# Modulated transformer block: feed-forward, gated delta-rule and convolution mixer, feed-forward

A Trainium2 kernel in Tile, and a series of changes to it. Each change is traced through the code, then its result is given.

The kernel carries an activation `h` of 128 partitions, 8 feature tiles and 512 tokens through a feed-forward, a two-branch mixer and a second feed-forward, each fed by a normalised and modulated copy `u`. `ada` streams modulation weights by DMA and VectorE reduces each tile to one column of `part`, from which `modulation` and `mod_scale` form `mod` and `ga`. Operands are split into a float32r high part and a remainder, and `product_steps` adds three TensorE matmuls per feature tile in PSUM. The eight PSUM banks are three `acc`, two `ch` and one each of `o`, `kq` and `tp`; the starting loop fills all eight with the first up-projections. Semaphores are generated from the recorded reads and writes, and a slot passes to its next tile only after the last access to the tile before it.

## The inputs

The reference program's inputs, by name, type and shape:

~~~text
x: float32 [1, 512, 1024]
c: float32 [1, 1024]
w_ada: float32 [1, 1024, 9216]
b_ada: float32 [1, 9216]
norm_ffn1: float32 [1, 1024]
w_ffn1_up: float32 [1, 1024, 5632]
w_ffn1_down: float32 [1, 2816, 1024]
norm_mix: float32 [1, 1024]
w_in: float32 [1, 1024, 7712]
conv_a: float32 [1, 3, 512]
conv_dn: float32 [1, 5, 3072]
a_log_fwd: float32 [1, 8]
dt_bias_fwd: float32 [1, 8]
a_log_bwd: float32 [1, 8]
dt_bias_bwd: float32 [1, 8]
dn_norm: float32 [1, 128]
w_a_out: float32 [1, 512, 1024]
w_b_out: float32 [1, 1024, 1024]
w_out: float32 [1, 1024, 1024]
norm_ffn2: float32 [1, 1024]
w_ffn2_up: float32 [1, 1024, 5632]
w_ffn2_down: float32 [1, 2816, 1024]
norm_final: float32 [1024]
~~~

## The kernel

This version passes the check below. Parts that the changes do not touch are left out, as marked.

~~~python
from contextlib import ExitStack
import concourse.bass as bass
import concourse.tile as tile
from concourse import mybir
from concourse._compat import with_exitstack
F32 = mybir.dt.float32
F32R = mybir.dt.float32r
I32 = mybir.dt.int32
ACT = mybir.ActivationFunctionType
ALU = mybir.AluOpType
AX = mybir.AxisListType
PSUM = bass.MemoryType.PSUM
DRAM = bass.MemoryType.DRAM
P = 128
T = 512
D = 1024
KT = D // P
FF = 2816
FT = FF // P
NC = T // P
H = 8
EPS = 1e-6
WOFF = 600
SL, NL, RAW, ZB, CP, FLB = 5, 5, 3, 1, 6, 2
RAW0, WF0 = 5, 3
E8 = 8
HP = 300
ACC, TP, CH = 3, 1, 2
A1, M1 = 50, 18
GROUPS = ((0, 1, 2), (3, 4, 5), (6, 7))
WT = 2
EMIT = """
# ... lines 33 to 37 left out
m a s5 y s7 a p6 s7 g p7 s6 m s6 s7*2 b5 m s7 s4 m b5 p7 m p7 a m a p6 m s3 i2 m s7*3 p6
""".split()
EMIT = [t for x in EMIT for t in [x.split("*")[0]] * int((x + "*1").split("*")[1])]
@with_exitstack
# ... lines 42 to 64 left out
):
    nc = tc.nc
    pe, act, dve, pool = nc.tensor, nc.scalar, nc.vector, nc.gpsimd
    def open_pool(stack, name, bufs=1, **kw):
        if "space" not in kw:
            kw["reuse_waits"] = "tile"
        return stack.enter_context(tc.tile_pool(name=name, bufs=bufs, **kw))
# ... lines 72 to 74 left out
    upool = open_pool(ctx, "upool")
    sm = {}
    lead = {}
    psum = open_pool(ctx, "psum", bufs=ACC, space=PSUM)
    psx = open_pool(ctx, "psx", bufs=1, space=PSUM)
    psum_ch = open_pool(ctx, "psum_ch", bufs=CH, space=PSUM)
    def bank(tag="acc", pool_=None):
        return (pool_ or psum).tile([P, 512], F32, tag=tag, name=tag, **({"bufs": TP} if tag == "tp" else {}))
    def idle_work(n):
        ps = bank()
        for i in range(n):
            pe.matmul(ps[:, 0:P], ident[:], ones[:], start=True, stop=True)
    ones = const.tile([P, P], F32, name="ones")
    pool.memset(ones[:], 1.0)
    ident = const.tile([P, P], F32, name="ident")
    pool.affine_select(out=ident[:], in_=ones[:], pattern=[[-1, P]], compare_op=ALU.is_equal,
                       fill=0.0, base=0, channel_multiplier=1)
    mhalf = const.tile([P, 32], F32, name="mhalf")
# ... lines 93 to 95 left out
    start.enter_context(tc.high_priority(1000))
    sm["p"] = open_pool(first, "small", bufs=2, side="right")
    h = open_pool(first, "big", side="right").tile([P, KT, T], F32, tag="big", name="h")
    sp0 = open_pool(start, "start")
    crow = sp0.tile([1, 2, T], F32, name="crow")
    tw = sp0.tile([P, 1], F32, name="tw")
    nc.scalar.dma_start(crow[:].rearrange("p a b -> p (a b)"), cT)
    for k in range(0, KT, 2):
        nc.sync.dma_start(h[:, k : k + 2, :], xT[:, k : k + 2, :])
    b_sb = const.tile([P, 72], F32, name="b_sb")
    nc.scalar.dma_start(b_sb[:], b_ada)
    nw = const.tile([P, 4, KT], F32, name="nw")
    nc.scalar.dma_start(nw[:], norms)
    act.activation(out=tw[:], in_=mhalf[:, 0:1], func=ACT.Silu)
    ssum = [sm["p"].tile([P, T], F32, tag="ssum", bufs=1, name="ssum"), None]
    for k in range(KT):
        if k == 0:
            act.activation(out=ssum[0][:], in_=h[:, k, :], func=ACT.Square)
            continue
        sq = sp0.tile([P, T], F32, tag="sq0", bufs=4, name="sq0")
        act.activation(out=sq[:], in_=h[:, k, :], func=ACT.Square)
        if k == KT - 1:
            ssum[1] = sq
        else:
            dve.tensor_add(ssum[0][:], ssum[0][:], sq[:])
    cs = sm["p"].tile([P, D], F32, tag="cs", bufs=1, name="cs")
    for i in range(2):
        ps = bank("o", psx) if i else bank("ch", psum_ch)
        pe.matmul(ps[:], ones[0:1, :], crow[:, i, :], start=True, stop=True)
        act.activation(out=cs[:, T * i : T * i + T], in_=ps[:], func=ACT.Silu)
    idle_work(14)
    part = const.tile([P, 72], F32, name="part")
    mod = const.tile([P, 72], F32, name="mod")
    ga = const.tile([P, 3, KT], F32, name="ga")
    def ada(n, sp=None):
        raw = (sp or wraw).tile([P, D], F32, tag="raw", name="raw")
        nc.sync.dma_start(raw[:], w_ada[n])
        dve.scalar_tensor_tensor(out=raw[:], in0=raw[:], scalar=1.0, in1=cs[:], op0=ALU.mult, op1=ALU.mult,
                                 accum_out=part[:, n : n + 1])
    def modulation(a, b, step=1):
        dve.tensor_add(mod[:, a:b:step], part[:, a:b:step], b_sb[:, a:b:step])
    def mod_scale(i, a=0, b=KT):
        dve.scalar_tensor_tensor(out=ga[:, i, a:b], in0=mod[:, 24 * i + 8 + a : 24 * i + 8 + b], scalar=1.0,
                                 in1=nw[:, i, a:b], op0=ALU.add, op1=ALU.mult)
    def mod_gate(i):
        dve.tensor_scalar(out=mod[:, 24 * i + 16 : 24 * i + 24], in0=mod[:, 24 * i + 16 : 24 * i + 24],
                          scalar1=0.5, scalar2=None, op0=ALU.mult)
    def weight(src, nk, sp=None):
        sp = sp or wsp
        with tc.high_priority(WOFF):
            raw = wraw.tile([P, nk, P], F32, tag="raw", name="raw")
            nc.sync.dma_start(raw[:], src)
            parts = []
            for k in range(0, nk, 4):
                n = min(4, nk - k)
                hi = sp.tile([P, n, P], F32R, tag="hi", name="hi")
                act.copy(hi[:], raw[:, k : k + n, :])
                lo = sp.tile([P, n, P], F32R, tag="lo", name="lo")
                dve.tensor_sub(lo[:], raw[:, k : k + n, :], hi[:].bitcast(F32))
                parts.append((hi, lo))
        return parts
    def product_steps(ps, w, rhs, k0, nk, first, last, t0=0, t1=T):
        rh, rl = rhs
        for k in range(nk):
            a, b = first and k == 0, last and k == nk - 1
            wh, wl = (x[:, k % 4, :] for x in w[k // 4])
            pe.matmul(ps[:, t0:t1], wh, rh[:, k0 + k, t0:t1], start=a, stop=False)
            pe.matmul(ps[:, t0:t1], wl, rh[:, k0 + k, t0:t1], start=False, stop=False)
            pe.matmul(ps[:, t0:t1], wh, rl[:, k0 + k, t0:t1], start=False, stop=b)
            yield
    def product(*args):
        for _ in product_steps(*args):
            pass
    def split(hi, lo, src):
        act.copy(hi, src)
        dve.tensor_sub(lo, src, hi.bitcast(F32))
    def square_in(sums, hk, k, t0=0, t1=T):
        if k == 0:
            act.activation(out=sums[0][:, t0:t1], in_=hk, func=ACT.Square)
            return
        sq = sm["p"].tile([P, t1 - t0], F32, tag="sq", name="sq")
        act.activation(out=sq[:], in_=hk, func=ACT.Square)
        if k == KT - 1:
            sums[1] = sq
        else:
            dve.tensor_add(sums[0][:, t0:t1], sums[0][:, t0:t1], sq[:])
    def new_sums():
        return [sm["p"].tile([P, T], F32, tag="ssum", bufs=1, name="ssum"), None]
    def rstd_bcast(sums, t0, t1, tag, keep=0):
        n = (t1 - t0) // P
        ps = bank("tp", psx)
        for i in range(n):
            pe.matmul(ps[:, i : i + 1], sums[0][:, t0 + i * P : t0 + (i + 1) * P], ones[:, 0:1], start=True,
                      stop=len(sums) == 1)
            if len(sums) == 2:
                pe.matmul(ps[:, i : i + 1], sums[1][:, i * P : (i + 1) * P], ones[:, 0:1], start=False, stop=True)
        if keep:
            idle_work(keep)
        ms = sm["p"].tile([P, NC], F32, tag="ms", name="ms")
        dve.tensor_scalar(out=ms[:, 0:n], in0=ps[:, 0:n], scalar1=1.0 / D, scalar2=EPS, op0=ALU.mult,
                          op1=ALU.add)
        rs = sm["p"].tile([P, NC], F32, tag="rs", name="rs")
        pool.tensor_tensor(out=rs[:, 0:n], in0=ms[:, 0:n], in1=mhalf[:, 0:n], op=ALU.pow)
        bc = bank(tag, psx)
        for i in range(n):
            pe.matmul(bc[:, i * P : i * P + P], rs[:, i : i + 1].to_broadcast([P, P]), ident[:], start=True, stop=True)
        return bc
    def new_u():
        return (upool.tile([P, KT, T], F32R, tag="uh", name="uh"), upool.tile([P, KT, T], F32R, tag="ul", name="ul"))
    def modulated(u, h, i, t0, t1, bc):
        uh, ul = u
        for k in range(KT):
            t = sm["p"].tile([P, t1 - t0], F32, tag="t", name="t")
            sh = mod[:, 24 * i + k : 24 * i + k + 1]
            dve.scalar_tensor_tensor(out=t[:], in0=h[:, k, t0:t1], scalar=ga[:, i, k : k + 1],
                                     in1=bc[:, 0 : t1 - t0], op0=ALU.mult, op1=ALU.mult)
            act.activation(out=uh[:, k, t0:t1], in_=t[:], func=ACT.Identity, bias=sh)
            dve.scalar_tensor_tensor(out=ul[:, k, t0:t1], in0=t[:], scalar=sh,
                                     in1=uh[:, k, t0:t1].bitcast(F32), op0=ALU.add, op1=ALU.subtract)
    HALVES = ((0, T // 2, "kq"), (T // 2, T, "o"))
    def residual(ws, rhs, gate, h, res, ssum, after, hp=0, tail=1, hook=None):
        def close(m, ps, r, t0, t1):
            dve.scalar_tensor_tensor(out=h[:, m, t0:t1], in0=ps[:, t0:t1], scalar=gate[:, m : m + 1],
                                     in1=r[:, t0:t1], op0=ALU.mult, op1=ALU.add)
            square_in(ssum, h[:, m, t0:t1], m, t0, t1)
        for m in range(KT - tail):
            ps, r = bank(), res(m)
            for i, (w, k0, nk, first, last) in enumerate(ws(m)):
                product(ps, weight(w, nk), rhs, k0, nk, first, last)
                if hook:
# ... lines 226 to 228 left out
        for m in range(KT - tail, KT):
            ww = [(weight(w, nk, lead["p"]), k0, nk, f, l) for w, k0, nk, f, l in ws(m)]
            held.append((m, ww, [bank()] * 2 if tail > 1 else [bank(), bank()], res(m)))
        def half(i):
            for m, ww, ps, r in held:
                for w, k0, nk, f, l in ww:
                    yield from product_steps(ps[i], w, rhs, k0, nk, f, l, *HALVES[i][:2])
        todo = [half(0), half(1)]
        for i, (t0, t1, tag) in enumerate(HALVES):
            for _ in todo[i]:
                pass
            with tc.high_priority(hp * i):
                for m, ww, ps, r in held:
                    close(m, ps[i], r, t0, t1)
                bc = rstd_bcast(ssum, t0, t1, tag)
            after(t0, t1, bc)
    def ffn(st, u, h, wu, wd, gate0, ssum, after, early=None, hook=None, hook2=None, hp=0, base=0):
        gp = open_pool(st, "gp")
        tp = open_pool(st, "ftp", bufs=2)
        gh = gp.tile([P, FT, T], F32R, name="gh")
        gl = gp.tile([P, FT, T], F32R, name="gl")
        if early is None:
            base = 4
            early = [bank() if m < 3 else bank("ch", psum_ch) for m in range(4)]
            ws = [weight(wu[m], KT, lead["p"]) for m in range(4)]
            for t0, t1, tag in HALVES:
                for w, ps in zip(ws, early):
                    product(ps, w, u, 0, KT, True, True, t0, t1)
        ne = len(early)
        for j in range(FT):
            ps = []
            for s in range(2):
                i = 2 * j + s - ne
                if i < 0:
                    ps.append(early[i])
                    continue
                ps.append(bank())
                product(ps[-1], weight(wu[i + base], KT), u, 0, KT, True, True)
                if hook:
                    hook(i)
            sa = tp.tile([P, T], F32, tag="sa", name="sa")
            act.activation(out=sa[:], in_=ps[0][:], func=ACT.Silu)
            dve.tensor_mul(sa[:], sa[:], ps[1][:])
            split(gh[:, j, :], gl[:, j, :], sa[:])
        residual(lambda m: [(wd[m, :, k0 : k0 + nk, :], k0, nk, k0 == 0, k0 == 16) for k0, nk in ((0, 8), (8, 8), (16, 6))],
                 (gh, gl), mod[:, gate0 : gate0 + KT], h, lambda m: h[:, m, :], ssum, after, hp, hook=hook2)
    def mixer(st, u, h, post):
        uh, ul = u
        u2 = None
        dnc = open_pool(st, "dnc")
        scr = open_pool(st, "scr", bufs=2, space=DRAM)
        hsave = scr.tile([P, KT, T], F32, tag="hsave", name="hsave")
        nc.scalar.dma_start(hsave[:], h[:])
        ybd = scr.tile([P, H, T], F32, tag="ybd", name="ybd")
        pad = scr.tile([P, KT, T], F32, tag="pad", name="pad")
        yad = scr.tile([P, 4, T], F32, tag="yad", name="yad")
        zd = scr.tile([P, H, T], F32, tag="zd", name="zd")
        gtd = scr.tile([P, 16, T], F32, tag="gtd", name="gtd")
        early, made, yb, away = {}, set(), [], []
        def project(i):
            made.add(i)
            if i in early:
                return early[i]
            ps = bank()
            product(ps, weight(w_in[i], KT), u, 0, KT, True, True)
            return ps
        dn = ExitStack()
# ... lines 296 to 298 left out
        with ExitStack() as dd:
            beta = dnc.tile([P, NC, 16], F32, name="beta")
            G = dnc.tile([P, 2, NC, H], F32, name="G")
            eG = dnc.tile([P, 2, NC, H], F32, name="eG")
            dt = open_pool(dd, "dt")
            tri = dt.tile([P, 2, P], F32, name="tri")
            pool.affine_select(out=tri[:, 0, :], in_=ones[:], pattern=[[1, P]], compare_op=ALU.is_ge,
                               fill=0.0, base=0, channel_multiplier=-1)
            pool.affine_select(out=tri[:, 1, :], in_=ones[:], pattern=[[-1, P]], compare_op=ALU.is_ge,
                               fill=0.0, base=0, channel_multiplier=1)
            raw = dt.tile([P, KT, 32], F32, tag="bar", name="bar")
            nc.sync.dma_start(raw[:], w_ba)
            bhi = dt.tile([P, KT, 32], F32R, tag="bah", name="bah")
            blo = dt.tile([P, KT, 32], F32R, tag="bal", name="bal")
            split(bhi[:], blo[:], raw[:])
            lp = open_pool(dd, "mlead", bufs=6)
            ew = {i: weight(w_in[i], KT, lp) for i in (12, 20, 28)}
            ps = bank("ch", psum_ch)
            def early_half(t0, t1):
                for i, w in ew.items():
                    if t0 == 0:
                        early[i] = bank()
                    product(early[i], w, u, 0, KT, True, True, t0, t1)
            for t0, t1 in ((0, T // 2), (T // 2, T)):
                for k in range(KT):
                    pe.matmul(ps[0:32, t0:t1], bhi[:, k, :], uh[:, k, t0:t1], start=k == 0, stop=False)
                    pe.matmul(ps[0:32, t0:t1], blo[:, k, :], uh[:, k, t0:t1], start=False, stop=False)
                    pe.matmul(ps[0:32, t0:t1], bhi[:, k, :], ul[:, k, t0:t1], start=False, stop=k == KT - 1)
                if t0 == 0:
                    early_half(t0, t1)
            bat = dt.tile([32, T], F32, tag="bat", name="bat")
            act.copy(bat[:], ps[0:32, :])
            ps = bank("tp", psx)
            for c in range(NC):
                pe.transpose(ps[:, 32 * c : 32 * c + 32], bat[:, P * c : P * c + P], ident[0:32, 0:32])
            tb = ps[:, 0 : 32 * NC].rearrange("p (c x) -> p c x", c=NC)
            act.activation(out=beta[:], in_=tb[:, :, 0:16], func=ACT.Sigmoid)
            x = dt.tile([P, NC, 16], F32, tag="spx", name="spx")
            dve.tensor_tensor(out=x[:], in0=tb[:, :, 16:32],
                              in1=hp_sb[:, 1, :].unsqueeze(1).to_broadcast([P, NC, 16]), op=ALU.add)
            nea = dt.tile([P, 16], F32, tag="nea", name="nea")
            act.activation(out=nea[:], in_=hp_sb[:, 0, :], func=ACT.Exp)
            e = dt.tile([P, NC, 16], F32, tag="spe", name="spe")
            act.activation(out=e[:], in_=x[:], func=ACT.Abs)
            act.activation(out=e[:], in_=e[:], func=ACT.Exp, scale=-1.0)
            s = dt.tile([P, NC, 16], F32, tag="sps", name="sps")
            dve.tensor_scalar(out=s[:], in0=e[:], scalar1=2.0, scalar2=None, op0=ALU.add)
            dve.reciprocal(s[:], s[:])
            dve.tensor_mul(s[:], s[:], e[:])
            s2 = dt.tile([P, NC, 16], F32, tag="sp2", name="sp2")
            dve.tensor_mul(s2[:], s[:], s[:])
            dve.tensor_scalar(out=e[:], in0=s2[:], scalar1=1.0 / 17, scalar2=None, op0=ALU.mult)
            for n in (15, 13, 11, 9, 7, 5, 3):
                dve.scalar_tensor_tensor(out=e[:], in0=e[:], scalar=1.0 / n, in1=s2[:], op0=ALU.add,
                                         op1=ALU.mult)
            dve.scalar_tensor_tensor(out=e[:], in0=e[:], scalar=1.0, in1=s[:], op0=ALU.add, op1=ALU.mult)
            dve.tensor_scalar(out=x[:], in0=x[:], scalar1=0.0, scalar2=None, op0=ALU.max)
            dve.scalar_tensor_tensor(out=x[:], in0=e[:], scalar=2.0, in1=x[:], op0=ALU.mult, op1=ALU.add)
            g = dt.tile([P, 2, NC, H], F32, tag="g", name="g")
            for d in range(2):
                dve.scalar_tensor_tensor(
                    out=g[:, d], in0=x[:, :, d * H : d * H + H], scalar=-1.0,
                    in1=nea[:, d * H : d * H + H].unsqueeze(1).to_broadcast([P, NC, H]),
                    op0=ALU.mult, op1=ALU.mult)
            ps = bank("tp", psx)
            for d in range(2):
                pe.matmul(ps[:, 32 * d : 32 * d + 32], tri[:, d, :], g[:, d].rearrange("p c h -> p (c h)"),
                          start=True, stop=True)
            act.copy(G[:].rearrange("p d c h -> p (d c h)"), ps[:, 0:64])
            act.activation(out=eG[:], in_=G[:], func=ACT.Exp)
            ps = bank("tp", psx)
            pe.transpose(ps[0:64, 0:P], G[:].rearrange("p d c h -> p (d c h)"), ident[:])
            gt = dt.tile([64, P], F32, tag="gt", name="gt")
            act.copy(gt[:], ps[0:64, 0:P])
            grow = scr.tile([H, 2, NC * P], F32, tag="grow", name="grow")
            nc.sync.dma_start(grow[:].rearrange("h d (c p) -> (d c) h p", p=P), gt[:])
            early_half(T // 2, T)
        with dn:
            slot = open_pool(dn, "slot", bufs=SL)
            t64 = [[one.tile([P, 8, 64], F32, name=f"t64_{i}{z}") for z in range(2)] for i in range(2)]
# ... lines 379 to 381 left out
            def taps(acc, src, w, n):
                mid = n // 2
                act.activation(out=acc[:], in_=src[:], func=ACT.Copy, scale=w[:, mid : mid + 1])
                for i in range(n):
                    o = i - mid
                    lo, hi = max(0, -o), T - max(0, o)
                    if o:
                        dve.scalar_tensor_tensor(out=acc[:, lo:hi], in0=src[:, lo + o : hi + o],
                                                 scalar=w[:, i : i + 1], in1=acc[:, lo:hi], op0=ALU.mult,
                                                 op1=ALU.add)
            def short_conv(i):
                ps = project(12 + i)
                acc = cp.tile([P, T], F32, tag="cacc", name="cacc")
                taps(acc, ps, cvd_sb[:, i], 5)
                return acc
            def build(hd, s):
# ... lines 398 to 400 left out
                E = [wk.tile([P, NC, P], F32, tag="E", bufs=4, name=x) for x in ("ef", "eb")]
# ... lines 402 to 407 left out
                qT = s["qT"] = slot.tile([P, T], F32, tag="qT", name="qT")
                act.activation(out=qT[:], in_=cq[:], func=ACT.Silu)
                kT = s["kT"] = slot.tile([P, T], F32, tag="kT", name="kT")
# ... lines 411 to 414 left out
                ss = slot.tile([P, 2, NC], F32, tag="ss", name="ss")
                junk = one.tile([P, P], F32, tag="junk", name="junk")
                def tok(src, dst, sq, tag="tp"):
                    ps = bank(tag, psx)
                    for c in range(NC):
                        pe.transpose(ps[:, c * P : c * P + P], src[:, c * P : c * P + P], ident[:])
                    if dst is not None:
                        act.copy(dst[:].rearrange("p c x -> p (c x)"), ps[:])
                    if sq is not None:
                        for c in range(NC):
                            act.activation(out=junk[:], in_=ps[:, c * P : c * P + P] if dst is None else dst[:, c, :],
                                           func=ACT.Square, accum_out=ss[:, sq, c : c + 1])
                kt = s["kt"] = slot.tile([P, NC, P], F32, tag="kt", name="kt")
                tok(kT, kt, 0)
                vt = s["vt"] = slot.tile([P, NC, P], F32, tag="vt", name="vt")
# ... lines 430 to 432 left out
                st_ = s["st"] = slot.tile([P, 8, 8], F32, tag="st", name="st")
# ... lines 434 to 470 left out
                nl = s["nl"] = slot.tile([P, 2, NC, P], F32, tag="nl", bufs=NL, name="nl")
                at = s["at"] = slot.tile([P, 2, NC, P], F32, tag="at", name="at")
# ... lines 473 to 493 left out
            def invert(heads):
                nb = 32 * len(heads)
                dl = scr.tile([4, P, 8, P], F32, tag="dl", name="dl")
                for i, s in enumerate(heads):
                    nc.sync.dma_start(dl[i], s["nl"][:].rearrange("p d c x -> p (d c) x"))
                A = one.tile([nb, 32, 32], F32, tag="A", name="A")
# ... lines 500 to 507 left out
                for j in range(1, 31):
                    n = 31 - j
                    tmp = one.tile([nb, 240], F32, tag="tmp", name="tmp")
# ... lines 511 to 515 left out
                da = scr.tile([P, 32, 32], F32, tag="da", name="da")
                nc.sync.dma_start(da[0:nb], A[:])
                return da
            def place(i, s, da, j):
                th, tht = t64[i]
                for b in range(4):
                    lo = 32 * j + 8 * b
                    co = 32 * (b % 2)
                    nc.sync.dma_start(th[32 * b : 32 * b + 32, :, co : co + 32],
                                      da[lo : lo + 8].rearrange("n r x -> r n x"))
                return merge(s, t64[i])
            def merge(s, tt):
# ... lines 528 to 533 left out
                w = one.tile([P, 8, 32], F32, tag="w", bufs=2, name="w")
# ... lines 535 to 561 left out
                w2 = one.tile([64, 8, 64], F32, tag="w2", bufs=2, name="w2")
# ... lines 563 to 574 left out
                def sc(x, lo):
                    return x[lo : lo + 64].unsqueeze(2).to_broadcast([64, NC, 64])
# ... lines 577 to 588 left out
            def scan(hd, s):
                kT, kt, vt, qT, at, f = (s[n] for n in ("kT", "kt", "vt", "qT", "at", "f"))
                ys, Ss = [{}, {}], [{}, {}]
                for step in range(NC):
                    for d in range(2):
                        c = step if d == 0 else NC - 1 - step
                        n = d * NC + c
                        S = Ss[d].get(c)
                        r = vt[:, c, :]
                        if S is not None:
                            ps = bank("ch", chp)
                            pe.matmul(ps[:, 0:P], kT[:, c * P : c * P + P], S[:], start=True, stop=True)
                            rt = wk.tile([P, P], F32, tag="r", bufs=4, name="r")
# ... lines 602 to 606 left out
                        y = ys[d][c] = wk.tile([P, P], F32, tag="y", bufs=16, name="y")
# ... lines 608 to 611 left out
                        if step < NC - 1:
                            yw = wk.tile([P, P], F32, tag="yw", bufs=4, name="yw")
# ... lines 614 to 617 left out
                            Sn = Ss[d][c + (1 if d == 0 else -1)] = wk.tile([P, P], F32, tag="S", bufs=12, name="S")
# ... lines 619 to 624 left out
                on = wk.tile([P, NC, P], F32, tag="on", bufs=1, name="on")
# ... lines 626 to 640 left out
                rr = wk.tile([P, 2, NC], F32, tag="rr", name="rr")
                junk = one.tile([P, P], F32, tag="junk", name="junk")
# ... lines 643 to 657 left out
                z = wk.tile([P, T], F32, tag="z", bufs=ZB, name="z")
# ... lines 659 to 669 left out
            S = [{} for _ in range(H)]
            def zgate(hd):
                pz = project(36 + hd)
                z = cp.tile([P, T], F32, tag="fl", bufs=FLB, name="zg")
                act.activation(out=z[:], in_=pz[:], func=ACT.Silu)
                nc.scalar.dma_start(zd[:, hd, :], z[:])
                S[hd]["z"] = True
                yield
            def branch_a(i):
                pv, pc = project(8 + i), project(4 + i)
                t = cp.tile([P, T], F32, tag="cacc", name="prea")
                acc = cp.tile([P, T], F32, tag="fl", bufs=FLB, name="acca")
                act.copy(acc[:], pv[:])
                dve.tensor_mul(t[:], pc[:], acc[:])
                yield
                taps(acc, t, cva_sb[:, i], 3)
                pb = project(i)
                dve.tensor_mul(acc[:], pb[:], acc[:])
                nc.scalar.dma_start(yad[:, i, :], acc[:])
                yield
            def gate(i):
                pg = project(44 + i)
                acc = cp.tile([P, T], F32, tag="fl", bufs=FLB, name="gacc")
                act.copy(acc[:], pg[:])
                nc.scalar.dma_start(gtd[:, i, :], acc[:])
                yield
            def branch_a_out():
                names = ("qT", "kT", "kt", "vt")
                yah = [slot.tile([P, T], F32R, tag=names[i], name="yah") for i in range(4)]
                yal = [slot.tile([P, T], F32R, tag=names[i], name="yal") for i in range(4)]
                for i in range(4):
                    ya = cp.tile([P, T], F32, tag="fl", bufs=FLB, name="ya")
                    nc.scalar.dma_start(ya[:], yad[:, i, :])
                    split(yah[i][:], yal[i][:], ya[:])
                for m in range(KT):
                    pa = bank()
                    (wh, wl), = weight(w_ao[m], 4)
                    for k in range(4):
                        pe.matmul(pa[:], wh[:, k, :], yah[k][:], start=k == 0, stop=False)
                        pe.matmul(pa[:], wl[:, k, :], yah[k][:], start=False, stop=False)
                        pe.matmul(pa[:], wh[:, k, :], yal[k][:], start=False, stop=k == 3)
                    acc = cp.tile([P, T], F32, tag="fl", bufs=FLB, name="pacc")
                    act.copy(acc[:], pa[:])
                    nc.scalar.dma_start(pad[:, m, :], acc[:])
                    yield
            def branch_b():
                while away:
                    i = away.pop(0)
                    t = cp.tile([P, T], F32, tag="cacc", name="yb")
                    nc.scalar.dma_start(t[:], ybd[:, i, :])
                    if not yb:
                        yb.extend(new_u())
                    split(yb[0][:, i, :], yb[1][:, i, :], t[:])
                    yield
            def chained(gens):
                for g in gens:
                    yield from g
# ... lines 727 to 729 left out
            def done(t):
                return t in live and live[t] is None
            def advance(t):
                kind, i = t[0], int(t[1:] or 0)
                if kind == "y" and (len(made) < 60 or not away):
                    return
                if kind in fill:
# ... lines 737 to 744 left out
                if t not in live:
                    g = i if kind == "i" else [i in x for x in GROUPS].index(True)
                    before = {"b": [], "i": [f"b{x}" for x in GROUPS[g]], "p": [f"p{i - 2}"] * (i > 1) + [f"i{g}"],
                              "s": [f"s{i - 2}"] * (i > 1) + [f"p{i}"]}[kind]
# ... lines 749 to 761 left out
        with ExitStack() as mg:
            sm["p"] = open_pool(post, "small2", bufs=2, side="right")
            h2 = open_pool(post, "big2", side="right").tile([P, KT, T], F32, name="h2")
            ssum = new_sums()
            lead2 = open_pool(post, "lead2", bufs=6, side="right")
            mw = open_pool(mg, "mw", bufs=2)
            mp = open_pool(mg, "mp")
            ybh, ybl = yb
            mh = mp.tile([P, KT, T], F32R, name="mh")
            ml = mp.tile([P, KT, T], F32R, name="ml")
            for m in range(KT):
                sa = mw.tile([P, T], F32, tag="sa", name="msa")
                nc.scalar.dma_start(sa[:], gtd[:, m, :])
                act.activation(out=sa[:], in_=sa[:], func=ACT.Sigmoid)
                pa = mw.tile([P, T], F32, tag="pa", name="mpa")
                nc.scalar.dma_start(pa[:], pad[:, m, :])
                dve.tensor_mul(sa[:], sa[:], pa[:])
                sb = mw.tile([P, T], F32, tag="sb", name="msb")
                nc.scalar.dma_start(sb[:], gtd[:, KT + m, :])
                act.activation(out=sb[:], in_=sb[:], func=ACT.Sigmoid)
                pb = bank()
                product(pb, weight(w_bo[m], KT), (ybh, ybl), 0, KT, True, True)
                dve.tensor_mul(sb[:], sb[:], pb[:])
                dve.tensor_add(sa[:], sa[:], sb[:])
                split(mh[:, m, :], ml[:, m, :], sa[:])
            def saved(m):
                hm = mw.tile([P, T], F32, tag="hm", bufs=4, name="hm")
                nc.scalar.dma_start(hm[:], hsave[:, m, :])
                return hm
            lead["p"] = open_pool(mg, "wlead", bufs=2 * WT)
            u2 = new_u()
            residual(lambda m: [(w_o[m], 0, KT, True, True)], (mh, ml), mod[:, 40:48], h2, saved, ssum,
                     lambda *t: modulated(u2, h2, 2, *t), tail=WT)
            lead["p"] = lead2
        return u2, h2, ssum
    lead["p"] = open_pool(first, "lead", bufs=6, side="right")
    u = new_u()
    bc = rstd_bcast(ssum, 0, T, "kq", 9)
    idle_work(8)
    bs = sp0.tile([P, T], F32, name="bs")
    act.copy(bs[:], bc[:])
    sp1 = open_pool(start, "start_raw", bufs=RAW0)
    early = [bank() for _ in range(ACC)] + [bank("ch", psum_ch) for _ in range(CH)] + [bank(x, psx) for x in ("o", "kq", "tp")]
    for k in range(KT):
        for n in (8 + k, k):
            ada(n, sp1)
        raw = sp1.tile([P, E8, P], F32, tag="wf", bufs=WF0, name="wf")
        nc.sync.dma_start(raw[:], w1f[k])
        wh = sp1.tile([P, E8, P], F32R, tag="wfh", bufs=2, name="wfh")
        act.copy(wh[:], raw[:])
        modulation(k, k + 9, 8)
        mod_scale(0, k, k + 1)
        sh = mod[:, k : k + 1]
        t = sp0.tile([P, T], F32, tag="t", bufs=2, name="t")
        dve.scalar_tensor_tensor(out=t[:], in0=h[:, k, :], scalar=ga[:, 0, k : k + 1], in1=bs[:], op0=ALU.mult,
                                 op1=ALU.mult)
        uh, ul = u[0][:, k, :], u[1][:, k, :]
        act.activation(out=uh, in_=t[:], func=ACT.Identity, bias=sh)
        dve.scalar_tensor_tensor(out=ul, in0=t[:], scalar=sh, in1=uh.bitcast(F32), op0=ALU.add, op1=ALU.subtract)
        wl = sp1.tile([P, E8, P], F32R, tag="wfl", bufs=2, name="wfl")
        dve.tensor_sub(wl[:], raw[:], wh[:].bitcast(F32))
        terms = ((wh, uh), (wh, ul), (wl, uh))
        steps = [(m, i) for i in range(3) for m in range(E8)] if k < KT - 1 else [(m, i) for m in range(E8) for i in range(3)]
        for m, i in steps:
            pe.matmul(early[m][:], terms[i][0][:, m, :], terms[i][1], start=k == 0 and i == 0,
                      stop=k == KT - 1 and i == 2)
    dn_w = const.tile([P, 1], F32, name="dn_w")
    nc.scalar.dma_start(dn_w[:], dnn)
    cva_sb = const.tile([P, 4, 3], F32, name="cva_sb")
    nc.scalar.dma_start(cva_sb[:], cva)
    cvd_sb = const.tile([P, 24, 5], F32, name="cvd_sb")
    nc.scalar.dma_start(cvd_sb[:], cvd)
    hp_sb = const.tile([P, 2, 16], F32, name="hp_sb")
    nc.scalar.dma_start(hp_sb[:], hp.unsqueeze(0).to_broadcast([P, 2, 16]))
    start.close()
    csd = open_pool(ctx, "csd", space=DRAM).tile([P, D], F32, name="csd")
    def spread(a, b, j0, j1, then):
        def hook(j):
            if j0 <= j < j1:
                for n in range(a + (b - a) * (j - j0) // (j1 - j0), a + (b - a) * (j + 1 - j0) // (j1 - j0)):
                    ada(n)
                    if n == 23:
                        modulation(16, 24)
                        mod_gate(0)
                if j == j1 - 1:
                    then()
        return hook
    def mixer_ready():
        modulation(24, 64)
        nc.sync.dma_start(csd[:], cs[:])
        mod_scale(1)
        mod_scale(2)
    def last_ready():
        modulation(64, 72)
        mod_gate(2)
    u1 = u
    with ExitStack() as st:
        u2 = new_u()
        ffn(st, u1, h, w1u, w1d, 16, ssum, lambda *t: modulated(u2, h, 1, *t), early,
            spread(16, A1, 0, 2 * FT - E8, lambda: None), spread(A1, 64, 0, M1, mixer_ready))
    first.close()
    with ExitStack() as st:
        u, h, ssum = mixer(st, u2, h, ctx)
    def final(t0, t1, bc):
        for k in range(KT):
            dve.scalar_tensor_tensor(out=h[:, k, t0:t1], in0=h[:, k, t0:t1], scalar=nw[:, 3, k : k + 1],
                                     in1=bc[:, 0 : t1 - t0], op0=ALU.mult, op1=ALU.mult)
            if k % 2:
                (nc.sync, nc.scalar)[k // 2 % 2].dma_start(out[:, k - 1 : k + 1, t0:t1], h[:, k - 1 : k + 1, t0:t1])
    with ExitStack() as st:
        cs = open_pool(st, "cs2").tile([P, D], F32, name="cs2")
        nc.scalar.dma_start(cs[:], csd[:])
        ffn(st, u, h, w2u, w2d, 64, ssum, final, hook=spread(64, 72, 8, 2 * FT - 8, last_ready), hp=HP)
def _layout(i):
    import numpy as np
    def a(name):
        return np.asarray(i[name])
    def cols(v):
        return v.reshape(-1, P).T
    def tiles(w):
        k, n = w.shape
        return w.reshape(k // P, P, n // P, P).transpose(2, 1, 0, 3)
    def up(w):
        t = tiles(w)
        return np.stack([t[:FT], t[FT:]], axis=1).reshape(2 * FT, P, KT, P)
# ... lines 887 to 892 left out
    arrays = {
# ... lines 894 to 899 left out
        "dnn": cols(a("dn_norm")[0]),
        "w1f": w1u[:E8].transpose(2, 1, 0, 3),
        "w1u": w1u[E8:],
        "w1d": tiles(a("w_ffn1_down")[0]),
        "w_in": tiles(w_in),
# ... lines 905 to 915 left out
def kernel(**inputs):
# ... lines 917 to 921 left out
    aps = [
        nc.dram_tensor(k, v.shape, mybir.dt.from_np(v.dtype), kind="ExternalInput").ap()
        for k, v in arrays.items()
    ]
    out = nc.dram_tensor("out", (P, KT, T), F32, kind="ExternalOutput").ap()
# ... lines 927 to 932 left out
~~~

## The check

Each version is built for the chip and then run in the instruction-level simulator with its race detector on. The run must end, and the outputs must be finite and agree with the reference within bounds. A version can fail by a data race (a PSUM bank conflict among them), a semaphore race, a deadlock, NaN or inf, wrong values, a read of memory that it has not written, or a refusal by the build. The simulator fills memory that was never written with NaN and refuses most reads of bytes that still belong to an earlier tile. Tile gives a tile its slot at its first write; tiles of one tag take their slots in the order in which the code first writes them, while other ready work may be reordered; a deadlock over slots is found when the kernel is built.

## Change 1, to the kernel above

~~~diff
--- before.py
+++ after.py
@@ -308,9 +308,10 @@
                                fill=0.0, base=0, channel_multiplier=1)
             raw = dt.tile([P, KT, 32], F32, tag="bar", name="bar")
             nc.sync.dma_start(raw[:], w_ba)
-            bhi = dt.tile([P, KT, 32], F32R, tag="bah", name="bah")
-            blo = dt.tile([P, KT, 32], F32R, tag="bal", name="bal")
-            split(bhi[:], blo[:], raw[:])
+            bw = dt.tile([P, KT, 64], F32R, name="bw")
+            split(bw[:, :, 0:32], bw[:, :, 32:64], raw[:])
+            sel = dt.tile([64, 32], F32, name="sel")
+            dve.tensor_add(sel[:], ident[0:64, 0:32], ident[0:64, 32:64])
             lp = open_pool(dd, "mlead", bufs=6)
             ew = {i: weight(w_in[i], KT, lp) for i in (12, 20, 28)}
             ps = bank("ch", psum_ch)
@@ -321,16 +322,15 @@
                     product(early[i], w, u, 0, KT, True, True, t0, t1)
             for t0, t1 in ((0, T // 2), (T // 2, T)):
                 for k in range(KT):
-                    pe.matmul(ps[0:32, t0:t1], bhi[:, k, :], uh[:, k, t0:t1], start=k == 0, stop=False)
-                    pe.matmul(ps[0:32, t0:t1], blo[:, k, :], uh[:, k, t0:t1], start=False, stop=False)
-                    pe.matmul(ps[0:32, t0:t1], bhi[:, k, :], ul[:, k, t0:t1], start=False, stop=k == KT - 1)
+                    pe.matmul(ps[0:64, t0:t1], bw[:, k, :], uh[:, k, t0:t1], start=k == 0, stop=False)
+                    pe.matmul(ps[0:64, t0:t1], bw[:, k, :], ul[:, k, t0:t1], start=False, stop=k == KT - 1)
                 if t0 == 0:
                     early_half(t0, t1)
-            bat = dt.tile([32, T], F32, tag="bat", name="bat")
-            act.copy(bat[:], ps[0:32, :])
+            bat = dt.tile([64, T], F32, tag="bat", name="bat")
+            act.copy(bat[:], ps[0:64, :])
             ps = bank("tp", psx)
             for c in range(NC):
-                pe.transpose(ps[:, 32 * c : 32 * c + 32], bat[:, P * c : P * c + P], ident[0:32, 0:32])
+                pe.matmul(ps[:, 32 * c : 32 * c + 32], bat[:, P * c : P * c + P], sel[:], start=True, stop=True)
             tb = ps[:, 0 : 32 * NC].rearrange("p (c x) -> p c x", c=NC)
             act.activation(out=beta[:], in_=tb[:, :, 0:16], func=ACT.Sigmoid)
             x = dt.tile([P, NC, 16], F32, tag="spx", name="spx")
@@ -801,7 +801,6 @@
     bs = sp0.tile([P, T], F32, name="bs")
     act.copy(bs[:], bc[:])
     sp1 = open_pool(start, "start_raw", bufs=RAW0)
-    early = [bank() for _ in range(ACC)] + [bank("ch", psum_ch) for _ in range(CH)] + [bank(x, psx) for x in ("o", "kq", "tp")]
     for k in range(KT):
         for n in (8 + k, k):
             ada(n, sp1)
@@ -813,15 +812,18 @@
         mod_scale(0, k, k + 1)
         sh = mod[:, k : k + 1]
         t = sp0.tile([P, T], F32, tag="t", bufs=2, name="t")
-        dve.scalar_tensor_tensor(out=t[:], in0=h[:, k, :], scalar=ga[:, 0, k : k + 1], in1=bs[:], op0=ALU.mult,
-                                 op1=ALU.mult)
+        dve.scalar_tensor_tensor(out=t[:], in0=h[:, k, :], scalar=ga[:, 0, k : k + 1], in1=bs[:] if k else bc[:],
+                                 op0=ALU.mult, op1=ALU.mult)
         uh, ul = u[0][:, k, :], u[1][:, k, :]
         act.activation(out=uh, in_=t[:], func=ACT.Identity, bias=sh)
         dve.scalar_tensor_tensor(out=ul, in0=t[:], scalar=sh, in1=uh.bitcast(F32), op0=ALU.add, op1=ALU.subtract)
         wl = sp1.tile([P, E8, P], F32R, tag="wfl", bufs=2, name="wfl")
         dve.tensor_sub(wl[:], raw[:], wh[:].bitcast(F32))
+        if k == 0:
+            early = [bank() for _ in range(ACC)] + [bank("ch", psum_ch) for _ in range(CH)]
+            early += [bank(x, psx) for x in ("o", "kq", "tp")]
         terms = ((wh, uh), (wh, ul), (wl, uh))
-        steps = [(m, i) for i in range(3) for m in range(E8)] if k < KT - 1 else [(m, i) for m in range(E8) for i in range(3)]
+        steps = [(m, i) for i in range(3) for m in range(E8)] if k == 0 else [(m, i) for m in range(E8) for i in range(3)]
         for m, i in steps:
             pe.matmul(early[m][:], terms[i][0][:, m, :], terms[i][1], start=k == 0 and i == 0,
                       stop=k == KT - 1 and i == 2)
~~~

The change packs the high and low halves of `raw` into one 64-column `bw`, sums them through `sel`, lets the first `scalar_tensor_tensor` read `bc`, and creates the `early` banks inside the loop. Two things are to be checked: whether multiplying `bat` by `sel` adds the two rows of each output column, and whether every read of `bc` precedes the first write of the `early` bank tagged `kq`.

`split(bw[:, :, 0:32], bw[:, :, 32:64], raw[:])` puts the high part in columns 0 to 31 and the remainder in 32 to 63. After the 16 matmuls of one token half, row r of `ps` holds high times (`uh` + `ul`), and row r + 32 holds the remainder times the same sum. `sel` adds two 64 by 32 blocks of `ident`, so its column x has ones at rows x and x + 32 only. The TensorE page of the Trainium skill gives a matmul as `lhsT.T @ rhs`, so each output column is `bat` row x plus row x + 32. The first half's group ends with its `stop` before the second half's `start`.

`bc` has two readers: the copy into `bs` and the k = 0 `scalar_tensor_tensor`. Both are traced before `early[6]`, the `kq` bank, is first written by the matmul with m = 6, i = 0. `kq` has one slot in `psx`, so that write waits for both readers. They need `ga`, `h` and `bc`, none of which comes from `early`, so the wait ends.

Verdict: it passes the check.

Result: the version passed the check.

## Change 2, on top of change 1

~~~diff
--- before.py
+++ after.py
@@ -797,13 +797,22 @@
     lead["p"] = open_pool(first, "lead", bufs=6, side="right")
     u = new_u()
     bc = rstd_bcast(ssum, 0, T, "kq", 9)
-    idle_work(8)
+    idle_work(6)
     bs = sp0.tile([P, T], F32, name="bs")
     act.copy(bs[:], bc[:])
     sp1 = open_pool(start, "start_raw", bufs=RAW0)
+    b1 = sp0.tile([P, KT], F32, name="b1")
+    dve.tensor_scalar(out=b1[:], in0=b_sb[:, KT : 2 * KT], scalar1=1.0, scalar2=None, op0=ALU.add)
+    def scale_shift(k):
+        ada(KT + k, sp1)
+        dve.scalar_tensor_tensor(out=ga[:, 0, k : k + 1], in0=part[:, KT + k : KT + k + 1], scalar=b1[:, k : k + 1],
+                                 in1=nw[:, 0, k : k + 1], op0=ALU.add, op1=ALU.mult)
+        ada(k, sp1)
+        modulation(k, k + 1)
+    scale_shift(0)
     for k in range(KT):
-        for n in (8 + k, k):
-            ada(n, sp1)
+        if k + 1 < KT:
+            scale_shift(k + 1)
         raw = sp1.tile([P, E8, P], F32, tag="wf", bufs=WF0, name="wf")
         nc.sync.dma_start(raw[:], w1f[k])
         wh = sp1.tile([P, E8, P], F32R, tag="wfh", bufs=2, name="wfh")
@@ -812,8 +821,8 @@
         mod_scale(0, k, k + 1)
         sh = mod[:, k : k + 1]
         t = sp0.tile([P, T], F32, tag="t", bufs=2, name="t")
-        dve.scalar_tensor_tensor(out=t[:], in0=h[:, k, :], scalar=ga[:, 0, k : k + 1], in1=bs[:] if k else bc[:],
-                                 op0=ALU.mult, op1=ALU.mult)
+        dve.scalar_tensor_tensor(out=t[:], in0=h[:, k, :], scalar=ga[:, 0, k : k + 1], in1=bs[:], op0=ALU.mult,
+                                 op1=ALU.mult)
         uh, ul = u[0][:, k, :], u[1][:, k, :]
         act.activation(out=uh, in_=t[:], func=ACT.Identity, bias=sh)
         dve.scalar_tensor_tensor(out=ul, in0=t[:], scalar=sh, in1=uh.bitcast(F32), op0=ALU.add, op1=ALU.subtract)
~~~

The change adds `b1` and `scale_shift`, which runs the `ada` calls one iteration ahead and forms `ga` from `part`, reads only `bs` in the loop, and shortens `idle_work`. Two things are to be checked: whether the `raw` tiles of `sp1` obtain and free their slots in the new order, and whether `ga[:, 0, k]` and `mod[:, k]` hold the intended values when the loop reads them.

`ada` is called for columns 8, 0, 9, 1, 10, 2 and so on, sixteen tiles of tag `raw` over five slots. Each tile is filled by one DMA, and its only other access is the in-place `scalar_tensor_tensor` that writes one column of `part`. That instruction needs the DMA and `cs`, and nothing from the loop's matmuls or from a later `raw`. The sixth tile, for column 2, therefore waits only for column 8's reduction, and the same holds down the list. The `w1f` tiles use tag `wf` with three slots of their own.

`scale_shift(k)` is called before iteration k reaches its body, so `part[:, k]` and `part[:, 8 + k]` are written by then; k = 7 was served in iteration 6. `ga[:, 0, k]` first gets (`part` + `b1`) times `nw`, where `b1` is the bias plus 1. The calls kept in the loop then write `mod` columns k and k + 8 and form `ga` again as (`mod` + 1) times `nw`, the same value up to rounding. All these writes are traced before the reads of `ga` and `sh`, and the recorded dependencies keep that order.

Verdict: it passes the check.

Result: the version passed the check.

## Change 3, on top of change 1

~~~diff
--- before.py
+++ after.py
@@ -107,15 +107,15 @@
     nw = const.tile([P, 4, KT], F32, name="nw")
     nc.scalar.dma_start(nw[:], norms)
     act.activation(out=tw[:], in_=mhalf[:, 0:1], func=ACT.Silu)
-    ssum = [sm["p"].tile([P, T], F32, tag="ssum", bufs=1, name="ssum"), None]
+    ssum = [sm["p"].tile([P, T], F32, tag="ssum", bufs=1, name="ssum")]
     for k in range(KT):
         if k == 0:
             act.activation(out=ssum[0][:], in_=h[:, k, :], func=ACT.Square)
             continue
         sq = sp0.tile([P, T], F32, tag="sq0", bufs=4, name="sq0")
         act.activation(out=sq[:], in_=h[:, k, :], func=ACT.Square)
-        if k == KT - 1:
-            ssum[1] = sq
+        if k >= KT - 2:
+            ssum.append(sq)
         else:
             dve.tensor_add(ssum[0][:], ssum[0][:], sq[:])
     cs = sm["p"].tile([P, D], F32, tag="cs", bufs=1, name="cs")
@@ -184,11 +184,10 @@
     def rstd_bcast(sums, t0, t1, tag, keep=0):
         n = (t1 - t0) // P
         ps = bank("tp", psx)
-        for i in range(n):
-            pe.matmul(ps[:, i : i + 1], sums[0][:, t0 + i * P : t0 + (i + 1) * P], ones[:, 0:1], start=True,
-                      stop=len(sums) == 1)
-            if len(sums) == 2:
-                pe.matmul(ps[:, i : i + 1], sums[1][:, i * P : (i + 1) * P], ones[:, 0:1], start=False, stop=True)
+        for j, sq in enumerate(sums):
+            for i in range(n):
+                o = i * P if j else t0 + i * P
+                pe.matmul(ps[:, i : i + 1], sq[:, o : o + P], ones[:, 0:1], start=j == 0, stop=j == len(sums) - 1)
         if keep:
             idle_work(keep)
         ms = sm["p"].tile([P, NC], F32, tag="ms", name="ms")
~~~

The change appends the last two squares of the starting loop to `ssum` and makes `rstd_bcast` loop over all entries of `sums` outside the columns of `ps`. Two things are to be checked: whether each column of `ps` keeps its partial sum across the `start` matmuls of the other columns, and whether every entry of `ssum` is a live tile of the current pass whenever `rstd_bcast` reads it.

With t0 = 0 and t1 = 512, n is 4. At j = 0 four matmuls with `start` go to columns 0 to 3 of one bank. The PSUM page of the Trainium skill says each clears the written bits of the whole bank on its quadrants, so only column 3 keeps its bit, and at j = 1 columns 0 to 2 are overwritten and lose `ssum[0]`. On the chip this fault lies in the values.

`ssum` now has three entries, and `square_in` replaces only index 1. The `rstd_bcast` in `residual` therefore still reads `ssum[2]`, the k = 7 `sq0` tile of pool `start`. `start.close()` frees that pool's bytes for `gp`, the next SBUF pool opened without `side="right"`, whose `gh` takes 45,056 bytes per partition. `gh` waits for that read; the read follows the new squares of `h`; those need down products that read `gh`.

So the splits of j = 0 and 1 cannot write `gh`, both `sa` slots stay held, and j = 2 gets none. Three later up products fill the `acc` slots, and the weight slots fill behind them. The build stops here, before any sum is lost.

Verdict: it deadlocks.

Result: the version deadlocked.

~~~text
DeadlockException: Deadlock detected!
Tile sa_578 (needed by I-579, InstActivation from kernel.py::269) is waiting for a slot of tag 'sa' (without tag= or offset=, a tile's tag is its name) of pool 'ftp' (bufs=2); all of that tag's slots are held by sa_568, sa_573.
Tile acc_704 (needed by I-715, InstMatmult from kernel.py::162) is waiting for a slot of tag 'acc' (without tag= or offset=, a tile's tag is its name) of pool 'psum' (bufs=3); all of that tag's slots are held by acc_588, acc_623, acc_666.
Tile hi_754 (needed by I-755, InstTensorCopy from kernel.py::152) is waiting for a slot of tag 'hi' (without tag= or offset=, a tile's tag is its name) of pool 'wsp' (bufs=3); all of that tag's slots are held by hi_707, hi_711, hi_750.
[cut]
~~~

## Change 4, on top of change 1

~~~diff
--- before.py
+++ after.py
@@ -107,15 +107,15 @@
     nw = const.tile([P, 4, KT], F32, name="nw")
     nc.scalar.dma_start(nw[:], norms)
     act.activation(out=tw[:], in_=mhalf[:, 0:1], func=ACT.Silu)
-    ssum = [sm["p"].tile([P, T], F32, tag="ssum", bufs=1, name="ssum"), None]
+    ssum = [sm["p"].tile([P, T], F32, tag="ssum", bufs=1, name="ssum")]
     for k in range(KT):
         if k == 0:
             act.activation(out=ssum[0][:], in_=h[:, k, :], func=ACT.Square)
             continue
         sq = sp0.tile([P, T], F32, tag="sq0", bufs=4, name="sq0")
         act.activation(out=sq[:], in_=h[:, k, :], func=ACT.Square)
-        if k == KT - 1:
-            ssum[1] = sq
+        if k >= KT - 2:
+            ssum.append(sq)
         else:
             dve.tensor_add(ssum[0][:], ssum[0][:], sq[:])
     cs = sm["p"].tile([P, D], F32, tag="cs", bufs=1, name="cs")
@@ -184,11 +184,10 @@
     def rstd_bcast(sums, t0, t1, tag, keep=0):
         n = (t1 - t0) // P
         ps = bank("tp", psx)
-        for i in range(n):
-            pe.matmul(ps[:, i : i + 1], sums[0][:, t0 + i * P : t0 + (i + 1) * P], ones[:, 0:1], start=True,
-                      stop=len(sums) == 1)
-            if len(sums) == 2:
-                pe.matmul(ps[:, i : i + 1], sums[1][:, i * P : (i + 1) * P], ones[:, 0:1], start=False, stop=True)
+        for j, sq in enumerate(sums):
+            for i in range(n):
+                o = i * P if j else t0 + i * P
+                pe.matmul(ps[:, i : i + 1], sq[:, o : o + P], ones[:, 0:1], start=j == 0, stop=j == len(sums) - 1)
         if keep:
             idle_work(keep)
         ms = sm["p"].tile([P, NC], F32, tag="ms", name="ms")
@@ -797,7 +796,7 @@
     lead["p"] = open_pool(first, "lead", bufs=6, side="right")
     u = new_u()
     bc = rstd_bcast(ssum, 0, T, "kq", 9)
-    idle_work(8)
+    idle_work(6)
     bs = sp0.tile([P, T], F32, name="bs")
     act.copy(bs[:], bc[:])
     sp1 = open_pool(start, "start_raw", bufs=RAW0)
~~~

The change appends the last two starting squares to `ssum`, makes `rstd_bcast` loop over `sums` outside the columns of `ps`, and cuts an `idle_work` call from 8 to 6. Two things are to be checked: whether the `ssum` handed on to `ffn` holds only tiles valid for its later `rstd_bcast` calls, and whether every column of `ps` accumulates all entries of `sums` under this `start` order.

The starting loop leaves `ssum` with three tiles: the running sum and the `sq0` tiles of k = 6 and k = 7, both from pool `start`. `ffn` passes the list to `residual`, where `square_in` rewrites index 0 and replaces index 1, but index 2 stays. `rstd_bcast` there loops over all three, so the k = 7 tile has a reader after `start.close()`.

The bytes of `start` go to `gp`, the next SBUF pool opened without `side="right"`, and `gh` (22 × 512 × 4 = 45,056 bytes per partition) cannot be written until that reader is done. The reader follows squares of `h` that need the down products, and these read `gh`. The circle is closed: `split` for j = 0 and 1 waits, the two `sa` slots of `ftp` are held, j = 2 has none, three later products occupy the three `acc` slots, and `wsp` and `wraw` fill.

The columns hold a second fault: four `start` matmuls at j = 0 share one bank, each clears the earlier columns' bits, and columns 0 to 2 lose `ssum[0]`. Slots are settled in the build, so the deadlock comes first. `idle_work(6)` only issues fewer unread matmuls.

Verdict: it deadlocks.

Result: the version deadlocked.

~~~text
DeadlockException: Deadlock detected!
Tile sa_576 (needed by I-577, InstActivation from kernel.py::269) is waiting for a slot of tag 'sa' (without tag= or offset=, a tile's tag is its name) of pool 'ftp' (bufs=2); all of that tag's slots are held by sa_566, sa_571.
Tile acc_702 (needed by I-713, InstMatmult from kernel.py::162) is waiting for a slot of tag 'acc' (without tag= or offset=, a tile's tag is its name) of pool 'psum' (bufs=3); all of that tag's slots are held by acc_586, acc_621, acc_664.
Tile hi_752 (needed by I-753, InstTensorCopy from kernel.py::152) is waiting for a slot of tag 'hi' (without tag= or offset=, a tile's tag is its name) of pool 'wsp' (bufs=3); all of that tag's slots are held by hi_705, hi_709, hi_748.
[cut]
~~~
